# A change to a kernel

A Trainium2 kernel in Tile. Each change is traced through the code before it is run; then its result is given, and at the end why.

## The inputs

From the reference program:

~~~python
D_MODEL = 1024
BATCH = 1
SEQ = 1024
DEPTH = 1
N_MEM = 256
EPS = 1e-6
MIX_WIDTH = D_MODEL
ATTN_WIDTH = MIX_WIDTH // 2
ATTN_HEAD_DIM = 64
ATTN_Q_HEADS = ATTN_WIDTH // ATTN_HEAD_DIM
ATTN_KV_HEADS = ATTN_Q_HEADS // 4
ATTN_KV_WIDTH = ATTN_KV_HEADS * ATTN_HEAD_DIM
WINDOW = 128
BLOCK = 128
HGRN_WIDTH = MIX_WIDTH - ATTN_WIDTH
HGRN_VAL_DIM = 128
HGRN_HEADS = HGRN_WIDTH // HGRN_VAL_DIM
HGRN_KEY_DIM = 128
HGRN_FDIM = HGRN_HEADS * HGRN_KEY_DIM
CHUNK = 64
IN_SPLITS = (ATTN_WIDTH, ATTN_KV_WIDTH, ATTN_KV_WIDTH, HGRN_FDIM, HGRN_FDIM, HGRN_WIDTH, HGRN_WIDTH)
IN_PROJ_WIDTH = sum(IN_SPLITS)
CA_HEADS = 4
CA_HEAD_DIM = D_MODEL // CA_HEADS
CA_WIDTH = CA_HEADS * CA_HEAD_DIM
D_FF = 2816
CONV_WIDTH = 3
kernel_name = "hybrid_swa_sink_hgrn2_memxattn_convffn"
_first_inputs = setup_inputs
_narrow_inputs = setup_inputs
~~~

The reference program's inputs, by name, type and shape:

~~~text
x: float32 [1, 1024, 1024]
mem: float32 [1, 256, 1024]
mix_pre_norm: float32 [1, 1024]
w_in: float32 [1, 1024, 2816]
attn_sinks: float32 [1, 8]
hgrn_lb_logits: float32 [2, 512]
hgrn_out_norm: float32 [1, 128]
w_out: float32 [1, 1024, 1024]
mix_post_norm: float32 [1, 1024]
ca_pre_norm: float32 [1, 1024]
mem_norm: float32 [1, 1024]
ca_wq: float32 [1, 1024, 1024]
ca_wk: float32 [1, 1024, 1024]
ca_wv: float32 [1, 1024, 1024]
ca_wo: float32 [1, 1024, 1024]
ca_post_norm: float32 [1, 1024]
ffn_pre_norm: float32 [1, 1024]
ffn_w_up: float32 [1, 1024, 5632]
ffn_conv_w: float32 [1, 3, 5632]
ffn_conv_b: float32 [1, 5632]
ffn_w_down: float32 [1, 2816, 1024]
ffn_post_norm: float32 [1, 1024]
~~~

## The kernel

This version passes the check below. Parts that the changes do not touch are left out, as marked.

~~~python
from contextlib import ExitStack
import numpy as np
import concourse.bass as bass
import concourse.tile as tile
from concourse import mybir
from concourse._compat import with_exitstack
F32 = mybir.dt.float32
F32R = mybir.dt.float32r
U8 = mybir.dt.uint8
AF = mybir.ActivationFunctionType
ALU = mybir.AluOpType
AX = mybir.AxisListType
PSUM = bass.MemoryType.PSUM
DRAM = bass.MemoryType.DRAM
P = 128
T = 1024
D = 1024
NM = 256
NB = T // P
KD = D // P
DFF = 2816
NF = DFF // P
EPS = 1e-6
NEG = -1e30
LEVELS = (1, 2, 4, 8, 16)
SWA_WAIT = 3
LEV_WAIT = 2
C_QA, C_KA, C_VA, C_QH, C_FH, C_IH, C_GH = 0, 512, 640, 768, 1280, 1792, 2304
@with_exitstack
def tile_layer(ctx: ExitStack, tc: tile.TileContext, a: dict, out: bass.AP):
    nc = tc.nc
    pe, act, dve, pool, sp = nc.tensor, nc.scalar, nc.vector, nc.gpsimd, nc.sync
    cpool = ctx.enter_context(tc.tile_pool(name="cpool", bufs=1))
    up = ctx.enter_context(tc.tile_pool(name="up", bufs=44))
    hs = ctx.enter_context(tc.tile_pool(name="hs", bufs=3))
    hh = ctx.enter_context(tc.tile_pool(name="hh", bufs=3))
    st = ctx.enter_context(tc.tile_pool(name="st", bufs=4))
    pj_pool = ctx.enter_context(tc.tile_pool(name="pj", bufs=2, space=PSUM))
    sm_pool = ctx.enter_context(tc.tile_pool(name="sm", bufs=4, space=PSUM))
    dram = ctx.enter_context(tc.tile_pool(name="dram", bufs=1, space=DRAM))
    count = [0]
    def nm(s):
        count[0] += 1
        return f"{s}_{count[0]}"
    def U(s, shape=(P, 1024), dt=F32):
        return up.tile(list(shape), dt, tag="u", name=nm(s))
    def HS(s, shape=(P, 1024), dt=F32):
        return hs.tile(list(shape), dt, tag="hs", name=nm(s))
    def HH(s, shape=(P, 1024), dt=F32):
        return hh.tile(list(shape), dt, tag="hh", name=nm(s))
    def ST(s, n):
        return st.tile([P, n], F32, tag=f"{s}{n}", name=nm(s))
    def PJ(s, shape=(P, 1024)):
        return pj_pool.tile(list(shape), F32, tag="pj", name=nm(s))
    def SM(s, shape=(P, 512)):
        return sm_pool.tile(list(shape), F32, tag="sm", name=nm(s))
    def split(src, hi, lo, eng=dve):
        act.copy(hi, src)
        eng.tensor_tensor(lo, src, hi.bitcast(F32), op=ALU.subtract)
    def split_u(src, s, shape=(P, 1024), eng=dve):
        hi, lo = U(s + "h", shape, F32R), U(s + "l", shape, F32R)
        split(src, hi, lo, eng)
        return hi, lo
    def rstd(ss, n=1, eps=EPS):
        r = ST("rstd", n)
        pool.tensor_scalar(r, ss, eps, None, op0=ALU.add)
        pool.tensor_tensor(r, r, mhalf[:, :n], op=ALU.pow)
        return r
    def mean_sq(src, junk):
        ss = ST("ss", 1)
        act.activation(junk, src, AF.Square, scale=1.0 / 32, accum_out=ss)
        return ss
    def bcast_row(v, s, alloc):
        t = alloc(s)
        sp.dma_start(t, v.rearrange("(a n) -> a n", a=1).to_broadcast([P, D]))
        return t
    late = tc.keep_in_program_order
    ident = cpool.tile([P, P], F32, name="ident")
    dve.memset(ident, 0.0)
    pool.affine_select(out=ident, in_=ident, compare_op=ALU.not_equal, fill=1.0,
                       base=0, pattern=[[-1, P]], channel_multiplier=1)
    mhalf = cpool.tile([P, 8], F32, name="mhalf")
    dve.memset(mhalf, -0.5)
    def load_x(tb, alloc):
        t = alloc("x")
        sp.dma_start(t, a["x"][tb * P:(tb + 1) * P, :])
        return t
    def tok_norm(xt, wrow, h):
        r = rstd(mean_sq(xt, h if h is not xt else U("sq")))
        dve.scalar_tensor_tensor(h, xt, r[:, 0:1], wrow, op0=ALU.mult, op1=ALU.mult)
        return h
    def new_half(s):
        return [(U(s + "h", (P, 2, 512), F32R), U(s + "l", (P, 2, 512), F32R)) for _ in range(4)]
    def turn_block(h, dst, b):
        c = slice(b * P, (b + 1) * P)
        for g in range(2):
            ps = SM("tp", (P, 4, P))
            for i in range(4):
                ft = g * 4 + i
                pe.transpose(ps[:, i, :], h[:, ft * P:(ft + 1) * P], ident)
            for i in range(2):
                act.copy(dst[2 * g + i][0][:, :, c], ps[:, 2 * i:2 * i + 2, :])
            for i in range(2):
                hi, lo = dst[2 * g + i]
                dve.tensor_tensor(lo[:, :, c], ps[:, 2 * i:2 * i + 2, :], hi[:, :, c].bitcast(F32), op=ALU.subtract)
    w_in, w_out, w_up, w_dn = a["w_in"], a["w_out"], a["ffn_w_up"], a["ffn_w_down"]
    def cols(w, *cs):
        return ("cols", [(w, c, n) for c, n in cs])
    def rows(w, *rs):
        return ("rows", [(w, r, n) for r, n in rs])
# ... lines 111 to 127 left out
    def load_next():
# ... lines 129 to 147 left out
        loaded.append(t)
    def ahead(la, sa):
        while len(loaded) < min(taken[0] + la, cap[0]):
            load_next()
        while len(ready) < min(taken[0] + sa, cap[0]):
# ... lines 153 to 160 left out
            ready.append(t)
    def weight(la=3, sa=1):
        taken[0] += 1
        ahead(la, 0)
        ahead(0, sa)
        r = ready[taken[0] - 1]
        ready[taken[0] - 1] = None
        return r
    lanes = [[], []]
    def tick():
        for lane in lanes:
            if lane:
                try:
                    next(lane[0])
                except StopIteration:
                    lane.pop(0)
    def drain():
        while any(lanes):
            tick()
    def feat_part(ps, wp, hts, t0, n):
        whi, wlo = wp
        half, c = t0 // 512, t0 % 512
        m = 0
        for k in range(KD):
            hhi, hlo = hts[half][k // 2]
            for l, r in ((whi, hhi), (whi, hlo), (wlo, hhi)):
                pe.matmul(ps[:, t0:t0 + n], l[:, k, :], r[:, k % 2, c:c + n],
                          start=(m == 0), stop=(m == 23))
                m += 1
    def feat(ps, wp, hts):
        whi, wlo = wp
        for k in range(KD):
            for j, (l, sel) in enumerate(((whi, 0), (whi, 1), (wlo, 0))):
                for half in range(2):
                    pe.matmul(ps[:, half * 512:(half + 1) * 512], l[:, k, :],
                              hts[half][k // 2][sel][:, k % 2, :],
                              start=(k == 0 and j == 0), stop=(k == KD - 1 and j == 2))
            tick()
    def to_tokens(src, s):
        dst = U(s, (P, NB, P))
        ps = PJ("tt", (P, NB, P))
        for b in range(NB):
            pe.transpose(ps[:, b, :], src[:, b * P:(b + 1) * P], ident)
        act.copy(dst, ps)
        return dst
    def wide_block(ps, wp, hts, tb):
        half, c = tb // 4, (tb % 4) * P
        m = 0
        for k in range(KD):
            hhi, hlo = hts[half][k // 2]
            whi, wlo = wp[k // 4]
            for l, r in ((hhi, whi), (hhi, wlo), (hlo, whi)):
                pe.matmul(ps[:, tb % 4, :], l[:, k % 2, c:c + P], r[:, k % 4, :],
                          start=(m == 0), stop=(m == 23))
                m += 1
            if k % 4 == 3:
                tick()
# ... lines 218 to 225 left out
    ps_k = PJ("pk")
    va, vh0 = U("va", (P, NB, P)), U("vh", (P, NB, P))
    for tb in range(2):
        tok_norm(xs[tb], wrow, xs[tb])
    for q in range(4):
        if q == 0:
            first = [weight(2, 0)]
        for tb in (2 * q, 2 * q + 1):
            turn_block(xs[tb], hT[tb // 4], tb % 4)
        if q == 0:
            first.append(weight(3, 0))
        if q < 3:
            for tb in (2 * q + 2, 2 * q + 3):
                tok_norm(xs[tb], wrow, xs[tb])
        else:
            ahead(3, 1)
        feat_part(ps_k, first[0], hT, q * 256, 256)
        if q % 2 == 0:
            ps_v = PJ("pv", (P, 4, 256))
        for tb in (2 * q, 2 * q + 1):
            wide_block(ps_v, first[1], hT, tb)
        if q % 2 == 1:
            act.copy(va[:, 2 * q - 2:2 * q + 2, :], ps_v[:, :, :P])
            act.copy(vh0[:, 2 * q - 2:2 * q + 2, :], ps_v[:, :, P:])
    ka = U("ka")
    act.copy(ka, ps_k)
    pv1 = HH("pv1", (P, 2, P))
    par = cpool.tile([P, 192], F32, name="par")
    late(sp.dma_start(pv1[0:1, 0, :], a["hgrn_out_norm"].rearrange("(r n) -> r n", n=P)))
    late(sp.dma_start(pv1[1:9, 0, :], a["hgrn_lb_logits"].rearrange("l (r n) -> (l r) n", n=P)))
    late(sp.dma_start(pv1[9:53, 0, :], a["ffn_conv_b"].rearrange("(r n) -> r n", n=P)))
    late(sp.dma_start(pv1[53:97, 0, :], a["ffn_conv_w"][0].rearrange("(r n) -> r n", n=P)))
    late(sp.dma_start(pv1[0:44, 1, :], a["ffn_conv_w"][1].rearrange("(r n) -> r n", n=P)))
    late(sp.dma_start(pv1[44:88, 1, :], a["ffn_conv_w"][2].rearrange("(r n) -> r n", n=P)))
    pst = SM("pst")
    pe.transpose(pst[:, 0:97], pv1[:97, 0, :], ident[:97, :97])
    pe.transpose(pst[:, 97:185], pv1[:88, 1, :], ident[:88, :88])
    late(dve.tensor_copy(par[:, :185], pst[:, :185]))
    for i in range(3):
        c = 53 + 44 * i + NF
        dve.tensor_scalar(par[:, c + 1:c + NF], par[:, c + 1:c + NF], -1.0, None, op0=ALU.mult)
    onw = cpool.tile([P, 1], F32, name="onw")
    dve.tensor_scalar(onw, par[:, 0:1], float(P ** 0.5), None, op0=ALU.mult)
    def conv_b(j):
        return par[:, 9 + j:10 + j]
    def conv_w(i, j):
        c = 53 + 44 * i + j
        return par[:, c:c + 1]
    lbm = cpool.tile([P, 4], F32, name="lbm")
    lb = cpool.tile([P, 4], F32, name="lb")
    omlb = cpool.tile([P, 4], F32, name="omlb")
    ksc = cpool.tile([P, 4], F32, name="ksc")
    e0 = cpool.tile([P, 8], F32, name="e0")
    dve.tensor_tensor(lbm, par[:, 1:5], par[:, 5:9], op=ALU.max)
    dve.tensor_tensor(e0[:, 0:4], par[:, 1:5], lbm, op=ALU.subtract)
    dve.tensor_tensor(e0[:, 4:8], par[:, 5:9], lbm, op=ALU.subtract)
    act.activation(e0, e0, AF.Exp)
    dve.tensor_tensor(lbm, e0[:, 0:4], e0[:, 4:8], op=ALU.add)
    dve.reciprocal(lbm, lbm)
    dve.tensor_tensor(lb, e0[:, 0:4], lbm, op=ALU.mult)
    dve.tensor_tensor(omlb, e0[:, 4:8], lbm, op=ALU.mult)
    dve.tensor_scalar(ksc, omlb, float(P ** -0.5), None, op0=ALU.mult)
    sink = cpool.tile([P, 8], F32, name="sink")
    late(sp.dma_start(sink, a["attn_sinks"].rearrange("(a n) -> a n", a=1).to_broadcast([P, 8])))
    swam = cpool.tile([P, 2 * P], F32, name="swam")
    late(sp.dma_start(swam, a["swa_mask"]))
    lvm = cpool.tile([P, 6, 32], U8, name="lvm")
    lvf = HS("lvf", (P, 6, 32))
    late(sp.dma_start(lvf, a["lev_mask"]))
    late(dve.tensor_copy(lvm, lvf))
    AT = U("AT", (P, NB, P))
    late(pool.memset(AT, 0.0))
    Ad = cpool.tile([P, NB, 32], F32, name="Ad")
    late(pool.memset(Ad, 0.0))
    HEADS = (slice(0, 64), slice(64, P))
    def head_split(src, s):
        hi, lo = [U(s + "s", (P, 1024), F32R) for _ in range(2)], U(s + "l", (P, 1024), F32R)
        for h, r in enumerate(HEADS):
            act.copy(hi[h][r], src[r])
            dve.tensor_tensor(lo[r], src[r], hi[h][r].bitcast(F32), op=ALU.subtract)
        return hi, lo
    kah, kal = head_split(ka, "ka")
    for h, r in enumerate(HEADS):
        sp.dma_start(kah[h][HEADS[1 - h]].bitcast(F32), kah[h][r].bitcast(F32))
    def q_split(src):
        hi, lo = head_split(src, "qa")
        for h, r in enumerate(HEADS):
            sp.dma_start(hi[h][HEADS[1 - h]].bitcast(F32), lo[r].bitcast(F32))
        return hi
    mT = [None] * 8
    def swa(j, q):
        for g in range(2):
            s = [HS("s", (P, 2, 2, 2 * P)) for _ in range(2)]
            mx = ST("mx", 8)
            for i in range(2):
                pss = [SM("s", (P, 2, 2 * P)) for _ in range(2)]
                first = g == 0 and i == 0
                for b in range(2):
                    n = g * 4 + 2 * i + b
                    lo = P if n == 0 else 0
                    qc, kc = slice(n * P, (n + 1) * P), slice((n - 1) * P + lo, (n + 1) * P)
                    for h in range(2):
                        pe.matmul(pss[h][:, b, lo:], q[h][:, qc], kah[h][:, kc], start=True, stop=False)
                    for h, r in enumerate(HEADS):
                        pe.matmul(pss[h][:, b, lo:], q[h][r, qc], kal[r, kc], start=False, stop=True)
                if first:
                    pool.memset(s[i][:, 0, :, :P], NEG)
                for h in range(2):
                    if first:
                        parts = ((0, 1, P), (1, 2, 0))
                    else:
                        parts = ((0, 2, 0),)
                    for b0, b1, lo in parts:
                        dve.scalar_tensor_tensor(
                            s[i][:, b0:b1, h, lo:], pss[h][:, b0:b1, lo:], 0.125,
                            swam[:, lo:].rearrange("p (a k) -> p a k", a=1)
                            .to_broadcast([P, b1 - b0, 2 * P - lo]),
                            op0=ALU.mult, op1=ALU.add)
                yield
            for i in range(2):
                dve.tensor_reduce(mx[:, 4 * i:4 * i + 4], s[i], axis=AX.X, op=ALU.max)
            sk = sink[:, j:j + 5:4].rearrange("p (a k) -> p a k", a=1).to_broadcast([P, 4, 2])
            mx3 = mx.rearrange("p (a k) -> p a k", k=2)
            dve.tensor_tensor(mx3, mx3, sk, op=ALU.max)
            nmx = ST("nmx", 8)
            dve.tensor_scalar(nmx, mx, -1.0, None, op0=ALU.mult)
            es = ST("es", 8)
            dve.tensor_tensor(es.rearrange("p (a k) -> p a k", k=2), sk,
                              mx3, op=ALU.subtract)
            act.activation(es, es, AF.Exp)
            sm = ST("sum", 8)
            for b in range(4):
                for h in range(2):
                    c = 2 * b + h
                    t = s[b // 2][:, b % 2, h]
                    act.activation(t, t, AF.Exp, bias=nmx[:, c:c + 1], accum_out=sm[:, c:c + 1])
            dve.tensor_tensor(sm, sm, es, op=ALU.add)
            ri = ST("ri", 8)
            dve.reciprocal(ri, sm)
            for b in range(4):
                t = s[b // 2][:, b % 2]
                dve.tensor_tensor(t, t, ri[:, 2 * b:2 * b + 2].rearrange("p (a k) -> p a k", k=1)
                                   .to_broadcast([P, 2, 2 * P]), op=ALU.mult)
            for _ in range(SWA_WAIT):
                yield
            po = SM("po", (P, 4, P))
            for b in range(4):
                n = g * 4 + b
                kbs = (1,) if n == 0 else (0, 1)
                pt = SM("pt", (P, 2, 2, P))
                ptt = HS("ptt", (P, 2, 2, P))
                for h in range(2):
                    for kb in kbs:
                        pe.transpose(pt[:, h, kb, :], s[b // 2][:, b % 2, h, kb * P:(kb + 1) * P], ident)
                act.copy(ptt[:, :, kbs[0]:, :], pt[:, :, kbs[0]:, :])
                yield
                for h in range(2):
                    r = slice(64 * h, 64 * h + 64)
                    for kb in kbs:
                        pe.matmul(po[r, b, :], va[:, n - 1 + kb, r], ptt[:, h, kb, :],
                                  start=(kb == kbs[0]), stop=(kb == 1))
            act.copy(mT[j][:, g * 512:(g + 1) * 512], po)
    def hgrn(j, f, qP, kS, v):
        Tt = HH("Tt")
        def v3(t, h):
            return t.rearrange("p (n w h) -> p n w h", w=2, h=h)
        for li, h in enumerate((0,) + LEVELS):
            ps = SM("lv", (P, NB, 32))
            for c in range(NB):
# ... lines 395 to 409 left out
        ps = SM("lv", (P, NB, 32))
# ... lines 411 to 418 left out
        for _ in range(LEV_WAIT):
            yield
        ps = SM("lv", (P, NB, 64))
# ... lines 422 to 426 left out
        for _ in range(LEV_WAIT):
            yield
        S = HH("S", (P, NB, P))
# ... lines 430 to 469 left out
        for _ in range(2):
# ... lines 471 to 479 left out
    def merge(qP, kS, tot, Tt, off, h):
        n = T // h
        src = tot[:, off:off + n] if tot is Tt else tot
        t2 = src.rearrange("p (n w) -> p n w", w=2)
        q4 = qP.rearrange("p (n w h) -> p n w h", w=2, h=h)
        k4 = kS.rearrange("p (n w h) -> p n w h", w=2, h=h)
        bc = [P, n // 2, h]
        dve.tensor_tensor(k4[:, :, 0, :], k4[:, :, 0, :], t2[:, :, 1:2].to_broadcast(bc), op=ALU.mult)
        dve.tensor_tensor(q4[:, :, 1, :], q4[:, :, 1, :], t2[:, :, 0:1].to_broadcast(bc), op=ALU.mult)
        noff = off + n if tot is Tt else 0
        dve.tensor_tensor(Tt[:, noff:noff + n // 2], t2[:, :, 0], t2[:, :, 1], op=ALU.mult)
        return Tt, noff
    ms = []
    def mem_load():
        for i in range(2):
            t = HS("mem")
            sp.dma_start(t, a["mem"][i * P:(i + 1) * P, :])
            ms.append(t)
        wrow = bcast_row(a["mem_norm"], "wmem", HS)
        for t in ms:
            tok_norm(t, wrow, t)
# ... lines 501 to 503 left out
        for _ in range(6):
# ... lines 505 to 519 left out
        ps = PJ("pqa")
# ... lines 521 to 544 left out
        ps = PJ("pg")
# ... lines 546 to 549 left out
        ps = PJ("pq")
# ... lines 551 to 554 left out
        ps = PJ("pf")
# ... lines 556 to 559 left out
        act.activation(kS, ps, AF.Sigmoid, scale=-1.0)
# ... lines 561 to 563 left out
    cvd = dram.tile([4, P, 2, NM], F32, name="cvd")
# ... lines 565 to 594 left out
    def tok_mm(ps, lhs, rhs):
        for k in range(KD):
            lhi, llo = lhs[k]
            rhi, rlo = rhs[k]
            for j, (l, r) in enumerate(((lhi, rhi), (lhi, rlo), (llo, rhi))):
                for ch in range(2):
                    pe.matmul(ps[:, ch * 512:(ch + 1) * 512], l, r[:, ch * 512:(ch + 1) * 512],
                              start=(k == 0 and j == 0), stop=(k == KD - 1 and j == 2))
    def post(src, wrow, xt, alloc):
        y = alloc("y")
        r = rstd(mean_sq(src, y))
        dve.tensor_tensor(y, src, wrow, op=ALU.mult)
        dve.scalar_tensor_tensor(y, y, r[:, 0:1], xt, op0=ALU.mult, op1=ALU.add)
        return y
    w_post = bcast_row(a["mix_post_norm"], "wpost", HS)
    w_pre = bcast_row(a["ca_pre_norm"], "wpre", HH)
    x1d = dram.tile([NB, P, D], F32, name="x1d")
    hT = []
    def out_split(tb):
        mh, ml = U("mh", (P, KD, P), F32R), U("ml", (P, KD, P), F32R)
        for k in range(KD):
            split(mT[k][:, tb * P:(tb + 1) * P], mh[:, k, :], ml[:, k, :])
        return [(mh[:, k, :], ml[:, k, :]) for k in range(KD)]
    def out_mm(m):
        ps = PJ("po")
        tok_mm(ps, m, wo)
        return ps
    def out_post(tb, ps):
        xt = load_x(tb, HH)
        x1 = post(ps, w_post, xt, HS)
        sp.dma_start(x1d[tb], x1)
        tok_norm(x1, w_pre, xt)
        if tb % 4 == 0:
            hT.append(new_half("hT2"))
        turn_block(xt, hT[tb // 4], tb % 4)
    pend, ms = None, [out_split(0), out_split(1)]
    for tb in range(NB):
        ps = out_mm(ms.pop(0))
# ... lines 633 to 640 left out
    VW = []
    def cv_split(h):
        t = HH("cv", (P, 2, NM))
        sp.dma_start(t, cvd[h])
        return split_u(t, "cv", (P, 2, NM))
    def vw_prep(h):
        return cv_split(h), [weight(3, 2) for _ in range(2)]
    PT = [[] for _ in range(4)]
    qT = [None] * KD
    def query(i):
        w, ps = weight(), PJ("cq")
        feat(ps, w, hT)
        qT[i] = split_u(ps, "cq")
    w2 = [weight(3, 2), weight(3, 1)]
    ps2 = [PJ("cq"), PJ("cq")]
    for half in range(2):
# ... lines 657 to 662 left out
    def scores(h):
        kh, kl = split_u(ckT[h // 2][:, (h % 2) * 2:(h % 2) * 2 + 2, :], "ck", (P, 2, NM))
        p = [HH("p", (P, 4, NM)) for _ in range(2)]
        for t2 in range(4):
            ps = SM("sc", (P, 2, NM))
            for i in range(2):
                c = slice((2 * t2 + i) * P, (2 * t2 + i + 1) * P)
                m = 0
                for d in range(2):
                    qh, ql = qT[2 * h + d]
                    for l, r in ((qh, kh), (qh, kl), (ql, kh)):
                        pe.matmul(ps[:, i, :], l[:, c], r[:, d, :], start=(m == 0), stop=(m == 5))
                        m += 1
                yield
            mx = ST("cmx", 2)
            dve.tensor_reduce(mx, ps, axis=AX.X, op=ALU.max)
            dve.tensor_scalar(mx, mx, -1.0 / 16, None, op0=ALU.mult)
            sm = ST("csum", 2)
            pt = p[t2 // 2][:, (t2 % 2) * 2:(t2 % 2) * 2 + 2, :]
            for i in range(2):
                act.activation(pt[:, i, :], ps[:, i, :], AF.Exp, scale=1.0 / 16, bias=mx[:, i:i + 1],
                               accum_out=sm[:, i:i + 1])
            ri = ST("cri", 2)
            dve.reciprocal(ri, sm)
            dve.tensor_tensor(pt, pt, ri.rearrange("p (a k) -> p a k", k=1).to_broadcast([P, 2, NM]),
                              op=ALU.mult)
        for _ in range(3):
            yield
        for half in range(2):
            hi, lo = U("pth", (P, 2, 512), F32R), U("ptl", (P, 2, 512), F32R)
            for mt in range(2):
                ps = SM("tp")
                for b in range(4):
                    pe.transpose(ps[:, b * P:(b + 1) * P], p[half][:, b, mt * P:(mt + 1) * P], ident)
                split(ps, hi[:, mt, :], lo[:, mt, :])
                yield
            PT[h].append((hi, lo))
    for h in range(3):
        lanes[0].append(scores(h))
        query(2 * h + 2)
        if h == 2:
            cv0 = cv_split(0)
            ahead(4, 3)
        query(2 * h + 3)
    lanes[0].append(scores(3))
    cur = cv0, [weight(3, 2) for _ in range(2)]
    for h in range(4):
        (vh, vl), wr = cur
        for mt in range(2):
            ps = PJ("vw")
            for d in range(2):
                for j, (l, r) in enumerate(((vh, wr[d][0]), (vh, wr[d][1]), (vl, wr[d][0]))):
                    for ch in range(2):
                        pe.matmul(ps[:, ch * 512:(ch + 1) * 512], l[:, d, mt * P:(mt + 1) * P],
                                  r[:, ch * 512:(ch + 1) * 512],
                                  start=(d == 0 and j == 0), stop=(d == 1 and j == 2))
                tick()
            VW.append(split_u(ps, "VW"))
            if mt == 0 and h < 3:
                cur = vw_prep(h + 1)
    drain()
    w_post = bcast_row(a["ca_post_norm"], "wpost", HS)
    w_pre = bcast_row(a["ffn_pre_norm"], "wpre", HH)
    x2d = dram.tile([NB, P, D], F32, name="x2d")
    gd = dram.tile([NF, P, T], F32, name="gd")
    hR = []
    def att_mm(tb):
        ps = PJ("co")
        c = slice((tb % 4) * P, (tb % 4 + 1) * P)
        tok_mm(ps, [(PT[h][tb // 4][0][:, mt, c], PT[h][tb // 4][1][:, mt, c])
                    for h in range(4) for mt in range(2)], VW)
        return ps
    def att_norm(tb, ps, filler=()):
        xt = HH("x1")
        sp.dma_start(xt, x1d[tb])
        x2 = post(ps, w_post, xt, HS)
        sp.dma_start(x2d[tb], x2)
        for f in filler:
            f()
        tok_norm(x2, w_pre, xt)
        return xt
    def att_turn(tb, h):
        if tb % 4 == 0:
            hR.append([U("hR", (P, 2, 512)) for _ in range(4)])
        c = slice((tb % 4) * P, (tb % 4 + 1) * P)
        for g in range(2):
            pt = SM("tp", (P, 4, P))
            for i in range(4):
                ft = g * 4 + i
                pe.transpose(pt[:, i, :], h[:, ft * P:(ft + 1) * P], ident)
            for i in range(2):
                act.copy(hR[tb // 4][2 * g + i][:, :, c], pt[:, 2 * i:2 * i + 2, :])
    raws, pw = {}, {}
    def up_src(j, half):
        c = P * j + (DFF if half else 0)
        return w_up[:, c:c + P].rearrange("(k p) n -> p k n", p=P)
    def up_load(j):
        if j < NF:
            raws[j] = [U("w", (P, KD, P)) for _ in range(2)]
            for half in range(2):
                sp.dma_start(raws[j][half], up_src(j, half))
    def wprep(j, n):
        if j >= NF:
            return
        ga, va_ = raws[j][:2]
        a1, a2, v1, v2 = ga[:, :4], ga[:, 4:], va_[:, :4], va_[:, 4:]
        if n == 5:
            raws[j].append(U("s", (P, 2, 4, P)))
            dve.tensor_tensor(raws[j][2][:, 0], v1, v2, op=ALU.add)
        elif n == 6:
            dve.tensor_tensor(raws[j][2][:, 1], raws[j][2][:, 0], a1, op=ALU.add)
        elif n == 3:
            dve.tensor_tensor(a2, a2, raws[j][2][:, 1], op=ALU.add)
        elif n == 7:
            dve.tensor_tensor(v1, v1, a1, op=ALU.add)
        wsplit(j, n, a1 if n == 1 else a2 if n in (2, 3) else v2 if n == 4 else v1 if n == 7
               else raws[j][2][:, n - 5])
    def wsplit(j, n, src):
        t = U("w", (P, 2, 4, P), F32R)
        split(src, t[:, 0], t[:, 1])
        pw[j, n] = t[:, 0], t[:, 1]
    tq = {}
    full, early_c, late_c = slice(0, 512), slice(0, 384), slice(384, 512)
    def rsplit(n, src, c=full):
        if n not in tq:
            tq[n] = [[U("th", (P, 2, 512), F32R) for _ in range(2)],
                     [U("tl", (P, 2, 512), F32R) for _ in range(2)]]
        for i in range(2):
            split(src[i][:, :, c], tq[n][0][i][:, :, c], tq[n][1][i][:, :, c])
    def t1(c):
        for x, y in zip(hR[0][:2], hR[1][:2]):
            dve.tensor_tensor(x[:, :, c], x[:, :, c], y[:, :, c], op=ALU.subtract)
        rsplit(5, hR[0][:2], c)
    def t3():
        for y, z in zip(hR[1][:2], hR[1][2:]):
            dve.tensor_tensor(y, z, y, op=ALU.subtract)
        rsplit(7, hR[1][:2])
    def t2():
        for x, z in zip(hR[0][:2], hR[1][2:]):
            dve.scalar_tensor_tensor(x, x, -1.0, z, op0=ALU.mult, op1=ALU.subtract)
        rsplit(6, hR[0][:2])
    def t4():
        for x, z in zip(hR[0][:2], hR[0][2:]):
            dve.scalar_tensor_tensor(x, x, -1.0, z, op0=ALU.mult, op1=ALU.subtract)
        rsplit(4, hR[0][:2])
    def run(ps, lhs, rhs, start, stop):
        (wh, wl), (th, tl) = lhs, rhs
        m, last = 0, 3 * len(wh) - 1
        for k in range(len(wh)):
            for l, r in ((wh, th), (wh, tl), (wl, th)):
                pe.matmul(ps, l[k], r[k // 2][:, k % 2, :], start=start and m == 0,
                          stop=stop and m == last, skip_group_check=True)
                m += 1
    def prod(ps, j, n, start, stop):
        run(ps, [[t[:, k, :] for k in range(4)] for t in pw.pop((j, n))], tq[n], start, stop)
    def plain(ps, w, half):
        p = (1, 2) if half == 0 else (0, 3)
        run(ps, [[t[:, k, :] for k in range(KD)] for t in w],
            [tq[p[0]][i] + tq[p[1]][i] for i in range(2)], True, True)
    def conv(u, j, c):
        act.activation(c, u, AF.Identity, scale=conv_w(2, j), bias=conv_b(j))
        dve.scalar_tensor_tensor(c[:, 1:], u[:, :T - 1], conv_w(1, j), c[:, 1:],
                                 op0=ALU.mult, op1=ALU.add)
        dve.scalar_tensor_tensor(c[:, 2:], u[:, :T - 2], conv_w(0, j), c[:, 2:],
                                 op0=ALU.mult, op1=ALU.add)
    def gate(u, j):
        g = HS("c")
        conv(u, j, g)
        act.activation(g, g, AF.Gelu_apprx_tanh)
        return g
    def value(u, j, g):
        c = HH("c")
        conv(u, NF + j, c)
        dve.tensor_tensor(c, g, c, op=ALU.mult)
        sp.dma_start(gd[j], c)
    class Pair:
        def __init__(self, j, x=None, z=None):
            self.j = j
            if x is None:
                xz = PJ("xz", (P, 2, 512))
                x, z = xz[:, 0], xz[:, 1]
            self.x, self.z = x, z
            self.ug = HS("ug")
        def q1(self):
            prod(self.x, self.j, 1, True, True)
            act.copy(self.ug[:, :512], self.x)
        def q2(self):
            y = SM("y")
            prod(y, self.j, 2, True, True)
            dve.tensor_tensor(self.ug[:, :512], y, self.ug[:, :512], op=ALU.add)
        def q5(self):
            self.uv = HH("uv")
            prod(self.z, self.j, 5, True, True)
            act.copy(self.uv[:, 512:], self.z)
        def q6(self):
            prod(self.x, self.j, 6, False, True)
            act.copy(self.ug[:, 512:], self.x)
        def q3(self):
            prod(self.z, self.j, 3, False, True)
            dve.tensor_tensor(self.ug[:, 512:], self.z, self.ug[:, 512:], op=ALU.add)
        def q7(self):
            prod(self.x, self.j, 7, False, True)
            dve.tensor_tensor(self.uv[:, 512:], self.x, self.uv[:, 512:], op=ALU.add)
        def q4(self):
            prod(self.x, self.j, 4, False, True)
            act.copy(self.uv[:, :512], self.x)
    pend = None
    for tb in range(NB):
        ps = att_mm(tb)
        if pend is not None:
            att_turn(pend[0], att_norm(*pend))
        if tb < 2:
            t = U("w", (P, KD, P))
            sp.dma_start(t, up_src(0, tb))
            raws[0, tb] = t
        elif tb < 4:
            pw[0, tb - 2] = split_u(raws.pop((0, tb - 2)), "w", (P, KD, P))
        if tb == 5:
            rsplit(1, hR[0][:2])
# ... lines 882 to 885 left out
    up_load(2)
    ug, uv = PJ("ug"), PJ("uv")
    plain(ug[:, :512], pw[0, 0], 0)
    plain(uv[:, :512], pw[0, 1], 0)
    c0 = early_c
    h = att_norm(*pend, filler=[lambda: rsplit(0, hR[1][:2], c0), lambda: rsplit(3, hR[1][2:], c0)])
    wprep(1, 1)
    wprep(1, 2)
    cur = Pair(1, SM("x"), SM("z"))
    cur.q1()
    att_turn(NB - 1, h)
    t1(c0)
    rsplit(0, hR[1][:2], late_c)
    rsplit(3, hR[1][2:], late_c)
# ... lines 900 to 902 left out
    t1(late_c)
    wprep(1, 5)
    plain(uv[:, 512:], pw[0, 1], 1)
    t2()
    wprep(1, 6)
    tq[0] = pw[0, 0] = pw[0, 1] = None
    cur.q5()
    value(uv, 0, g)
    cur.q6()
    t3()
    wprep(1, 3)
    wprep(1, 7)
    cur.q3()
    wprep(2, 1)
    wprep(1, 4)
    t4()
    cur.q7()
    wprep(2, 5)
    g = gate(cur.ug, 1)
    wprep(2, 2)
    wprep(2, 6)
    up_load(3)
    for j in range(2, NF):
        prev, cur = cur, Pair(j)
        cur.q1()
        wprep(j, 3)
        wprep(j, 7)
        cur.q5()
        wprep(j + 1, 1)
        wprep(j, 4)
        up_load(j + 2)
        cur.q2()
        wprep(j + 1, 5)
        wprep(j + 1, 2)
        cur.q6()
        wprep(j + 1, 6)
        prev.q4()
        value(prev.uv, j - 1, g)
        if j < NF - 1:
            cur.q3()
            cur.q7()
            g = gate(cur.ug, j)
    w_fpost = bcast_row(a["ffn_post_norm"], "wfp", U)
    chunks = [(0, 1)] + [tuple(range(c, c + 4)) for c in range(2, NF, 4)]
    dn = {}
    def dn_prep(j):
        g, w = HS("g"), HH("wd")
        sp.dma_start(w, w_dn[j * P:(j + 1) * P, :])
        sp.dma_start(g, gd[j])
        dn[j] = split_u(g, "g"), split_u(w, "wd")
    yacc = [None] * NB
    def finish(tb, yw, ss, xt):
        r = ST("rstd", 1)
        pool.tensor_scalar(r, ss[:, 0:1], ss[:, 1:2], EPS, op0=ALU.add, op1=ALU.add)
        pool.tensor_tensor(r, r, mhalf[:, :1], op=ALU.pow)
        for ch in range(2):
            c = slice(ch * 512, (ch + 1) * 512)
            dve.scalar_tensor_tensor(yw[:, c], yw[:, c], r[:, 0:1], xt[:, c], op0=ALU.mult, op1=ALU.add)
            sp.dma_start(out[tb * P:(tb + 1) * P, c], yw[:, c])
    def down(n, js):
        last, fin = n == len(chunks) - 1, None
        junk = U("junk") if last else None
        nxt = [] if last else list(chunks[n + 1])
        for tb in range(NB):
            if yacc[tb] is None:
                yacc[tb] = U("yacc")
            if last:
                xt, yw, ss = HH("x2"), HS("yw"), ST("ss", 2)
                sp.dma_start(xt, x2d[tb])
            if tb % 2 == 1 and nxt:
                dn_prep(nxt.pop(0))
            for ch in range(2):
                c = slice(ch * 512, (ch + 1) * 512)
                ps = SM("dn")
                m = 0
                for j in js:
                    (ghi, glo), (whi, wlo) = dn[j]
                    for l, r in ((ghi, whi), (ghi, wlo), (glo, whi)):
                        pe.matmul(ps, l[:, tb * P:(tb + 1) * P], r[:, c],
                                  start=(m == 0), stop=(m == 3 * len(js) - 1))
                        m += 1
                y = yacc[tb][:, c]
                if n == 0:
                    act.copy(y, ps)
                else:
                    dve.tensor_tensor(y, ps, y, op=ALU.add)
                if last:
                    act.activation(junk[:, c], y, AF.Square, scale=1.0 / 32, accum_out=ss[:, ch:ch + 1])
                    dve.tensor_tensor(yw[:, c], y, w_fpost[:, c], op=ALU.mult)
            if last:
                if fin is not None:
                    finish(*fin)
                fin = (tb, yw, ss, xt)
            yield
        if last:
            finish(*fin)
        for j in js:
            dn[j] = None
    for j in chunks[0]:
        dn_prep(j)
    first = down(0, chunks[0])
    cur.q3()
    next(first)
    cur.q7()
    g = gate(cur.ug, NF - 1)
    next(first)
    cur.q4()
    next(first)
    value(cur.uv, NF - 1, g)
    for _ in first:
        pass
    for n, js in list(enumerate(chunks))[1:]:
        for _ in down(n, js):
            pass
_INS = ['x', 'mem', 'mix_pre_norm', 'w_in', 'attn_sinks', 'hgrn_lb_logits', 'hgrn_out_norm',
        'w_out', 'mix_post_norm', 'ca_pre_norm', 'mem_norm', 'ca_wq', 'ca_wk', 'ca_wv', 'ca_wo',
        'ca_post_norm', 'ffn_pre_norm', 'ffn_w_up', 'ffn_conv_w', 'ffn_conv_b', 'ffn_w_down',
        'ffn_post_norm']
def _constants():
    q = np.arange(P)[:, None]
    k = np.arange(2 * P)[None, :]
    d = q + P - k
    swa = np.where((d >= 0) & (d < P), 0.0, NEG).astype(np.float32)
    s = (np.arange(P) % 32)[:, None, None]
    t = np.arange(32)[None, None, :]
    lev = [s == t] + [(s // h + 1 == t // h) & (t // h % 2 == 1) for h in LEVELS]
    lev = np.concatenate(lev, axis=1).astype(np.float32)
    return {"swa_mask": swa, "lev_mask": np.ascontiguousarray(lev)}
def kernel(**inputs):
    import concourse.bacc as _bacc
    from concourse.bass_utils import run_bass_kernel_spmd as _run
    nc = _bacc.Bacc("TRN2", target_bir_lowering=False, num_devices=1)
    arrays, args = {}, {}
    data = {}
    for name in _INS:
        v = np.asarray(inputs[name])
        data[name] = v if name == 'hgrn_lb_logits' else v[0]
    data.update(_constants())
    for name, v in data.items():
        v = np.ascontiguousarray(v)
        arrays[f"in_{name}"] = v
        args[name] = nc.dram_tensor(f"in_{name}", v.shape, mybir.dt.from_np(v.dtype),
                                    kind="ExternalInput").ap()
    out = nc.dram_tensor("out_0", (T, D), F32, kind="ExternalOutput").ap()
    with tile.TileContext(nc) as tc:
        tile_layer(tc, args, out)
    r = _run(nc, [arrays], core_ids=[0])
    return r.results[0]["out_0"].reshape(1, T, D)
~~~

## The check

Each version is built for the chip and then run in the instruction-level simulator with its race detector on. The run must end, and the outputs must be finite and agree with the reference within bounds. A version can fail by a data race, a semaphore race, a deadlock, NaN or inf, wrong values, a read of memory that it has not written, or a refusal by the build. The simulator fills memory that was never written with NaN and refuses most reads of bytes that still belong to an earlier tile. Tile gives a tile its slot at its first write; tiles of one tag take their slots in the order in which the code first writes them, while other ready work may be reordered; a deadlock over slots is found when the kernel is built. The race detector takes semaphore waits and drains, with what follows from them, as order. Queue order serves between TensorE's matmuls and transposes, except in the row-tile case below; on another engine it does not order a compute instruction's write after an earlier compute instruction's read, whatever the distance. It also counts as data races, when nothing orders them, two engines on one PSUM bank and 32-partition quadrant, reads included; two matmuls from different row tiles of one tiling mode into one bank and quadrant; and two Pool instructions in which different Q7 cores both read or both write the same 16 partitions, the cores being counted from each operand's start partition. A wait on an engine's compute instruction covers its earlier compute instructions. Most reads of SBUF or PSUM bytes last written under another tensor's name are refused, padding included.

## Change 1, to the kernel above

~~~diff
--- before.py
+++ after.py
@@ -298,17 +298,20 @@
     Ad = cpool.tile([P, NB, 32], F32, name="Ad")
     late(pool.memset(Ad, 0.0))
     HEADS = (slice(0, 64), slice(64, P))
-    def head_split(src, s):
-        hi, lo = [U(s + "s", (P, 1024), F32R) for _ in range(2)], U(s + "l", (P, 1024), F32R)
+    def head_split(src, s, lo):
+        hi = [U(s + "s", (P, 1024), F32R) for _ in range(2)]
         for h, r in enumerate(HEADS):
             act.copy(hi[h][r], src[r])
-            dve.tensor_tensor(lo[r], src[r], hi[h][r].bitcast(F32), op=ALU.subtract)
-        return hi, lo
-    kah, kal = head_split(ka, "ka")
-    for h, r in enumerate(HEADS):
-        sp.dma_start(kah[h][HEADS[1 - h]].bitcast(F32), kah[h][r].bitcast(F32))
+            dve.tensor_tensor(lo[h][r], src[r], hi[h][r].bitcast(F32), op=ALU.subtract)
+        return hi
+    kal = [U("kal", (P, 1024), F32R) for _ in range(2)]
+    kah = head_split(ka, "ka", kal)
+    for t in (kah, kal):
+        for h, r in enumerate(HEADS):
+            sp.dma_start(t[h][HEADS[1 - h]].bitcast(F32), t[h][r].bitcast(F32))
     def q_split(src):
-        hi, lo = head_split(src, "qa")
+        lo = U("qal", (P, 1024), F32R)
+        hi = head_split(src, "qa", [lo, lo])
         for h, r in enumerate(HEADS):
             sp.dma_start(hi[h][HEADS[1 - h]].bitcast(F32), lo[r].bitcast(F32))
         return hi
@@ -326,8 +329,7 @@
                     qc, kc = slice(n * P, (n + 1) * P), slice((n - 1) * P + lo, (n + 1) * P)
                     for h in range(2):
                         pe.matmul(pss[h][:, b, lo:], q[h][:, qc], kah[h][:, kc], start=True, stop=False)
-                    for h, r in enumerate(HEADS):
-                        pe.matmul(pss[h][:, b, lo:], q[h][r, qc], kal[r, kc], start=False, stop=True)
+                        pe.matmul(pss[h][:, b, lo:], q[h][:, qc], kal[h][:, kc], start=False, stop=True)
                 if first:
                     pool.memset(s[i][:, 0, :, :P], NEG)
                 for h in range(2):
@@ -724,7 +726,8 @@
     w_post = bcast_row(a["ca_post_norm"], "wpost", HS)
     w_pre = bcast_row(a["ffn_pre_norm"], "wpre", HH)
     x2d = dram.tile([NB, P, D], F32, name="x2d")
-    gd = dram.tile([NF, P, T], F32, name="gd")
+    gd = dram.tile([8, NF // 2, P, 512], F32, name="gd")
+    wsd = dram.tile([8, NF // 2, P, 512], F32, name="wsd")
     hR = []
     def att_mm(tb):
         ps = PJ("co")
@@ -834,7 +837,42 @@
         c = HH("c")
         conv(u, NF + j, c)
         dve.tensor_tensor(c, g, c, op=ALU.mult)
-        sp.dma_start(gd[j], c)
+        rows_out(j, c)
+    held = {}
+    def rows_out(j, c):
+        m = j // 2
+        if j % 2 == 0:
+            t = U("gt", (P, 2, 512))
+            dve.tensor_tensor(t[:, 0], c[:, :512], c[:, 512:], op=ALU.subtract)
+            sp.dma_start(gd[1, m], c[:, :512])
+            sp.dma_start(gd[5, m], t[:, 0])
+            held[m] = c, t
+        else:
+            c0, t = held.pop(m)
+            t4 = U("gt", (P, 512))
+            dve.scalar_tensor_tensor(t[:, 1], t[:, 0], -1.0, c[:, 512:], op0=ALU.mult, op1=ALU.subtract)
+            dve.tensor_tensor(c0[:, 512:], c[:, 512:], c0[:, 512:], op=ALU.subtract)
+            dve.scalar_tensor_tensor(t4, t[:, 1], -1.0, c[:, :512], op0=ALU.mult, op1=ALU.subtract)
+            sp.dma_start(gd[2, m], c[:, :512])
+            sp.dma_start(gd[3, m], c[:, 512:])
+            sp.dma_start(gd[6, m], t[:, 1])
+            sp.dma_start(gd[7, m], c0[:, 512:])
+            sp.dma_start(gd[4, m], t4)
+    def dn_src(k, half, m):
+        r = (2 * m + k) * P
+        return w_dn[r:r + P, half * 512:half * 512 + 512]
+    def dn_sums(m):
+        t = U("ws", (P, 2, 512))
+        pool.dma_start(t[:, 0], dn_src(0, 1, m))
+        pool.dma_start(t[:, 1], dn_src(0, 0, m))
+        pool.dma_start(t[:, 0], dn_src(1, 1, m), accum_op=ALU.add)
+        pool.dma_start(t[:, 1], dn_src(0, 1, m), accum_op=ALU.add)
+        pool.dma_start(wsd[5, m], t[:, 0])
+        pool.dma_start(wsd[7, m], t[:, 1])
+        pool.dma_start(t[:, 0], dn_src(0, 0, m), accum_op=ALU.add)
+        pool.dma_start(wsd[6, m], t[:, 0])
+        pool.dma_start(t[:, 0], dn_src(1, 0, m), accum_op=ALU.add)
+        pool.dma_start(wsd[3, m], t[:, 0])
     class Pair:
         def __init__(self, j, x=None, z=None):
             self.j = j
@@ -924,6 +962,10 @@
     up_load(3)
     for j in range(2, NF):
         prev, cur = cur, Pair(j)
+        if j % 2 == 0:
+            dn_sums(j // 2 - 1)
+            if j == NF - 2:
+                dn_sums(j // 2)
         cur.q1()
         wprep(j, 3)
         wprep(j, 7)
@@ -942,78 +984,120 @@
             cur.q3()
             cur.q7()
             g = gate(cur.ug, j)
-    w_fpost = bcast_row(a["ffn_post_norm"], "wfp", U)
-    chunks = [(0, 1)] + [tuple(range(c, c + 4)) for c in range(2, NF, 4)]
-    dn = {}
-    def dn_prep(j):
-        g, w = HS("g"), HH("wd")
-        sp.dma_start(w, w_dn[j * P:(j + 1) * P, :])
-        sp.dma_start(g, gd[j])
-        dn[j] = split_u(g, "g"), split_u(w, "wd")
+    NM2 = NF // 2
+    PASSES = (1, 5, 6, 3, 7, 2, 4)
+    steps = [(n, m) for n in PASSES for m in range(NM2)]
+    dn_raw, dn_op = [], []
+    def dn_load():
+        n, m = steps[len(dn_raw)]
+        t = U("dn", (P, 2, 512))
+        sp.dma_start(t[:, 1], {1: dn_src(0, 0, m), 2: dn_src(1, 0, m), 4: dn_src(1, 1, m)}.get(n, wsd[n, m]))
+        sp.dma_start(t[:, 0], gd[n, m])
+        dn_raw.append(t)
+    def dn_ahead(i, la, sa):
+        while len(dn_raw) < min(i + la, len(steps)):
+            dn_load()
+        while len(dn_op) < min(i + sa, len(steps)):
+            k = len(dn_op)
+            dn_op.append(split_u(dn_raw[k], "dn", (P, 2, 512)))
+            dn_raw[k] = None
+    def dn_mm(ps, i, b, start, stop):
+        hi, lo = dn_op[i]
+        c = slice(b * P, b * P + P)
+        for k, (l, r) in enumerate(((hi, hi), (hi, lo), (lo, hi))):
+            pe.matmul(ps, l[:, 0, c], r[:, 1, :], start=start and k == 0, stop=stop and k == 2,
+                      skip_group_check=True)
+    bank_a, bank_b = [], []
     yacc = [None] * NB
-    def finish(tb, yw, ss, xt):
+    n1, n2 = slice(0, 512), slice(512, 1024)
+    fins = {}
+    def fin_half(tb, src, ch):
+        if tb not in fins:
+            fins[tb] = HH("x2"), HS("yw"), ST("ss", 2)
+            sp.dma_start(fins[tb][0], x2d[tb])
+        xt, yw, ss = fins[tb]
+        c = (n1, n2)[ch]
+        act.activation(junk[:, c], src, AF.Square, scale=1.0 / 32, accum_out=ss[:, ch:ch + 1])
+        dve.tensor_tensor(yw[:, c], src, w_fpost[:, c], op=ALU.mult)
+    def finish(tb):
+        xt, yw, ss = fins.pop(tb)
         r = ST("rstd", 1)
         pool.tensor_scalar(r, ss[:, 0:1], ss[:, 1:2], EPS, op0=ALU.add, op1=ALU.add)
         pool.tensor_tensor(r, r, mhalf[:, :1], op=ALU.pow)
-        for ch in range(2):
-            c = slice(ch * 512, (ch + 1) * 512)
+        for c in (n1, n2):
             dve.scalar_tensor_tensor(yw[:, c], yw[:, c], r[:, 0:1], xt[:, c], op0=ALU.mult, op1=ALU.add)
             sp.dma_start(out[tb * P:(tb + 1) * P, c], yw[:, c])
-    def down(n, js):
-        last, fin = n == len(chunks) - 1, None
-        junk = U("junk") if last else None
-        nxt = [] if last else list(chunks[n + 1])
-        for tb in range(NB):
-            if yacc[tb] is None:
-                yacc[tb] = U("yacc")
-            if last:
-                xt, yw, ss = HH("x2"), HS("yw"), ST("ss", 2)
-                sp.dma_start(xt, x2d[tb])
-            if tb % 2 == 1 and nxt:
-                dn_prep(nxt.pop(0))
-            for ch in range(2):
-                c = slice(ch * 512, (ch + 1) * 512)
-                ps = SM("dn")
-                m = 0
-                for j in js:
-                    (ghi, glo), (whi, wlo) = dn[j]
-                    for l, r in ((ghi, whi), (ghi, wlo), (glo, whi)):
-                        pe.matmul(ps, l[:, tb * P:(tb + 1) * P], r[:, c],
-                                  start=(m == 0), stop=(m == 3 * len(js) - 1))
-                        m += 1
-                y = yacc[tb][:, c]
-                if n == 0:
-                    act.copy(y, ps)
-                else:
-                    dve.tensor_tensor(y, ps, y, op=ALU.add)
-                if last:
-                    act.activation(junk[:, c], y, AF.Square, scale=1.0 / 32, accum_out=ss[:, ch:ch + 1])
-                    dve.tensor_tensor(yw[:, c], y, w_fpost[:, c], op=ALU.mult)
-            if last:
-                if fin is not None:
-                    finish(*fin)
-                fin = (tb, yw, ss, xt)
+    def drain_pass(n, b, ps):
+        tb = b if n in (1, 2, 4) else b + 4
+        if n == 1 or n == 5:
+            yacc[tb] = yacc[tb] or U("yacc")
+            act.copy(yacc[tb][:, n1 if n == 1 else n2], ps)
+        elif n == 6:
+            act.copy(yacc[tb][:, n1], ps)
+        elif n != 4:
+            y = yacc[tb][:, n2 if n == 7 else n1]
+            dve.tensor_tensor(y, ps, y, op=ALU.add)
+        if n == 4:
+            fin_half(tb, ps, 1)
+            finish(tb)
+    later = []
+    def down():
+        for p, n in enumerate(PASSES[:-1]):
+            if n == 1:
+                bank_a.extend(SM("dn") for _ in range(4))
+            elif n == 5:
+                for _ in range(2):
+                    t = PJ("dn", (P, 2, 512))
+                    bank_b.extend((t[:, 0], t[:, 1]))
+            elif n == 2:
+                for i in range(2):
+                    t = PJ("dn", (P, 2, 512))
+                    bank_b[2 * i:2 * i + 2] = [t[:, 0], t[:, 1]]
+            bank = (bank_a, bank_b)[p % 2]
+            for m in range(NM2):
+                i = p * NM2 + m
+                more = max(0, min(11, (i - 3 * NM2) // 2))
+                dn_ahead(i, 5 + more, 2 + more)
+                for b in range(4):
+                    dn_mm(bank[b], i, b, n in (1, 5, 2) and m == 0, m == NM2 - 1)
+                dn_op[i] = None
+                if later and m % 2 == 1:
+                    later.pop(0)()
+                yield
+            for b in range(4):
+                drain_pass(n, b, bank[b])
+            if n == 7:
+                for tb in range(4, NB):
+                    later.append(lambda tb=tb: (fin_half(tb, yacc[tb][:, n1], 0),
+                                                fin_half(tb, yacc[tb][:, n2], 1), finish(tb)))
+        base = 6 * NM2
+        for b in range(4):
+            fin_half(b, yacc[b][:, n1], 0)
+            for m in range(NM2):
+                dn_ahead(base + m, NM2, NM2)
+                dn_mm(bank_a[b], base + m, b, False, m == NM2 - 1)
+                if b == 3:
+                    dn_op[base + m] = None
+            drain_pass(4, b, bank_a[b])
             yield
-        if last:
-            finish(*fin)
-        for j in js:
-            dn[j] = None
-    for j in chunks[0]:
-        dn_prep(j)
-    first = down(0, chunks[0])
+    steps_of = down()
+    def go(n):
+        for _ in range(n):
+            next(steps_of, None)
+    dn_ahead(0, 4, 2)
     cur.q3()
-    next(first)
+    go(1)
     cur.q7()
     g = gate(cur.ug, NF - 1)
-    next(first)
+    go(2)
     cur.q4()
-    next(first)
+    go(1)
     value(cur.uv, NF - 1, g)
-    for _ in first:
+    w_fpost = bcast_row(a["ffn_post_norm"], "wfp", U)
+    dve.tensor_scalar(w_fpost[:, n2], w_fpost[:, n2], -1.0, None, op0=ALU.mult)
+    junk = U("junk")
+    for _ in steps_of:
         pass
-    for n, js in list(enumerate(chunks))[1:]:
-        for _ in down(n, js):
-            pass
 _INS = ['x', 'mem', 'mix_pre_norm', 'w_in', 'attn_sinks', 'hgrn_lb_logits', 'hgrn_out_norm',
         'w_out', 'mix_post_norm', 'ca_pre_norm', 'mem_norm', 'ca_wq', 'ca_wk', 'ca_wv', 'ca_wo',
         'ca_post_norm', 'ffn_pre_norm', 'ffn_w_up', 'ffn_conv_w', 'ffn_conv_b', 'ffn_w_down',
~~~

### Trace

1. The hunks, in diff order.
- `head_split` takes `lo` from its caller. `kal` becomes two full `u` tiles, each half filled by an SBUF-to-SBUF DMA; `q_split` passes `[lo, lo]`.
- `swa`: the second score matmul uses all 128 partitions of `q[h]` and `kal[h]`.
- DRAM: `gd` becomes `[8, 11, P, 512]`; `wsd` is new with the same shape.
- `value` calls `rows_out`, which keeps an even row's `c` (tag `hh`) and `t` (tag `u`) in `held` until the odd row. `dn_sums` builds weight sums with Pool accumulating DMAs.
- The `j` loop calls `dn_sums`.
- The down projection becomes seven passes over 11 pairs, with `bank_a` (4 `sm` tiles), `bank_b` (2 `pj` tiles), `fin_half`, `finish` and `go`; `w_fpost` has its second half negated.

2. `head_split` and `swa`. Does `kal[h]` have every partition written? `act.copy(hi[h][r], src[r])` and `dve.tensor_tensor(lo[h][r], ...)` write 64 partitions. `sp.dma_start(t[h][HEADS[1 - h]]..., t[h][r]...)` writes the other 64, for `kah` and `kal` alike. For h=0, q[0] holds qhi in rows 0-63 and qlo in rows 64-127. The first matmul gives qhi·khi + qlo·khi and the second now gives qhi·klo + qlo·klo. That is the full product, with one tiny term more than before. Both matmuls use 128 rows, so they are one row tile. In `q_split` both entries of `[lo, lo]` are one tile, with disjoint partitions written. Values and initialisation hold.

3. Algebra of the seven products. Name A11, A12 as the even and odd rows at tokens 0-511, A21, A22 at 512-1023; B11, B12 as w_dn row 2m halves, B21, B22 row 2m+1.
`rows_out` gives gd[1]=A11, gd[5]=A11−A21, gd[6]=−(A11−A21)−A22, gd[7]=A22−A21, gd[2]=A12, gd[3]=A22, gd[4]=A11−A21+A22−A12.
`dn_sums` gives wsd[5]=B12+B22, wsd[7]=B11+B12, wsd[6]=B11+B12+B22, wsd[3]=all four; passes 1, 2, 4 read B11, B21, B22.
`bank_a` after passes 1 and 6 is U=(A21−A22)B11+(A21−A11−A22)(B12+B22). U+P5+P3 = A21B11+A22B21, right for tokens 512 on, left columns. U+P7+P5 = −(A21B12+A22B22). U+P7+P4 = −(A11B12+A12B22). P1+P2 is right. The minus sign on the right columns meets `w_fpost[:, n2]` times −1.0, and the square ignores the sign. No wrong value here.

4. PSUM. `start` is true only for n in (1, 5, 2) with m=0, so 6, 7 and 4 add to `bank_a` and 3 adds to `bank_b`. Each accumulator is one 2 KiB bank of its own. On the Trainium skill's PSUM page, VectorE and ScalarE accesses leave the written-bits alone and a synchronised read in mid-group is allowed, so the drains between passes keep the sums. Four `sm` tiles are taken by `bank_a` at pass 1; the last `SM("y")` was in `cur.q2()`, done before. `bank_b` is first written in pass 5, after `go(1)`, `go(2)`, `go(1)` have run only m=0..3 of pass 1, so `Pair(21)`'s `pj` slot has already had its last reader in `cur.q4()`. PSUM slots turn over.

5. `dn_sums`. The accumulating DMAs are issued by Pool, which the skill's DMA page requires for accumulate; each reads and writes the same tile `t`, and Tile's dependencies put a wait on the earlier one. Stores to `wsd` read `t` before the next accumulate writes it, again a tracked write-after-read. In the loop, j=2 gives m=0, j=4 gives m=1, j=20 gives m=9 and 10: all 11 are written.

6. The `hh` pool: `hh = ... bufs=3`, and `HH` gives every tile the one tag `hh`. Question: does holding `c` for one row longer still fit three slots? The tiles of this tag in the FFN phase are `self.uv = HH("uv")` in `q5` and `c = HH("c")` in `value`. Before the change, `c` ended at `sp.dma_start(gd[j], c)`, and at most uv of the previous pair, uv of the current pair and one `c` were live: three, exactly full.

7. First trips after the change, by order of first writes.
- `cur.q5()` of Pair(1): `act.copy(self.uv[:, 512:], self.z)` first writes uv1. Slot one.
- `value(uv, 0, g)`: here `uv` is a PSUM tile; `act.activation(c, u, AF.Identity, ...)` first writes c0. Slot two. `rows_out(0, c0)` stores `c[:, :512]` and puts c0 in `held[0]`.
- Loop j=2: `cur.q5()` of Pair(2) first writes uv2. Slot three.
- `prev.q4()` writes uv1, then `value(prev.uv, 1, g)` wants c1, a fourth slot.

8. Can any of the three be free by then?
uv1: read by `conv(u, NF + j, c)` itself, whose first instruction is the write of c1 and whose next two also read uv1. It stays live until after c1 has its slot.
c0: its last accesses are in the odd branch, `dve.tensor_tensor(c0[:, 512:], c[:, 512:], c0[:, 512:], ...)` and `sp.dma_start(gd[7, m], c0[:, 512:])`. These read c1's contents or follow from them, so c0 is freed only after c1 exists.
uv2: its last reader is `value(prev.uv, 2, g)` at j=3, whose c2 is first written after c1 within the tag.
So c1 waits on uv1, c0 or uv2, and each waits on c1.

9. Could reordering help, with uv2 first written after c1? Tiles of one tag are first written in code order, and `cur.q5()` stands above `value(prev.uv, j - 1, g)` in the loop body, so uv2 takes its slot ahead of c1. Older `hh` tiles (`w_pre`, the `xt` of `att_norm`) only use slots up and cannot add any. The diff leaves `bufs=3` as it was. The same count returns at every even j: at j=4, uv3, c2, uv4 are live and c3 is wanted; at j=20, uv19, c18, uv20 and c19. The cycle is met on the first odd row, on every schedule.

10. Remaining places. `held`'s `t` and `t4` are `u` tiles, in a pool of 44. The later `fin_half` takes `hh`, `hs` and `st` tiles and frees them in `finish`, one block at a time. `ahead` and `load_next` are partly left out and are not needed for the count in steps 7 to 9.

11. Weighing. The algebra, accumulation flags and DRAM indexing hold. The slot cycle in `hh` is certain and independent of timing, and it is found while the kernel is built, before anything could run. The forecast is a deadlock over `hh` slots at c1, the odd row's `c` in `value`.

Verdict before the run: it deadlocks (chance of passing: 4 in 100).

### Result

The version deadlocked.

~~~text
DeadlockException: Deadlock detected!
Tile c_1056_7813 (needed by I-7814, InstActivation from kernel.py::826) is waiting for a slot of tag 'hh' of pool 'hh' (bufs=3); all of that tag's slots are held by c_1020_7600, uv_1019_7586, uv_1046_7737.
If the tiles on a line above must be live at the same time, raise bufs= for their tag or give some of them another tag.
  line 1131, in kernel: with tile.TileContext(nc) as tc:
~~~

## Trying a fix

Steps 7 and 8 found it: `c_1056_7813` is c1, refused all three `hh` slots, held by c0 (`c_1020_7600`), uv1 (`uv_1019_7586`) and uv2 (`uv_1046_7737`). Only c0's upper half must outlive its row; the unused half of `t` can carry it.

~~~diff
--- before.py
+++ after.py
@@ -845,18 +845,19 @@
             t = U("gt", (P, 2, 512))
             dve.tensor_tensor(t[:, 0], c[:, :512], c[:, 512:], op=ALU.subtract)
+            act.copy(t[:, 1], c[:, 512:])
             sp.dma_start(gd[1, m], c[:, :512])
             sp.dma_start(gd[5, m], t[:, 0])
-            held[m] = c, t
+            held[m] = t
         else:
-            c0, t = held.pop(m)
-            t4 = U("gt", (P, 512))
-            dve.scalar_tensor_tensor(t[:, 1], t[:, 0], -1.0, c[:, 512:], op0=ALU.mult, op1=ALU.subtract)
-            dve.tensor_tensor(c0[:, 512:], c[:, 512:], c0[:, 512:], op=ALU.subtract)
-            dve.scalar_tensor_tensor(t4, t[:, 1], -1.0, c[:, :512], op0=ALU.mult, op1=ALU.subtract)
+            t = held.pop(m)
+            t4 = U("gt", (P, 2, 512))
+            dve.scalar_tensor_tensor(t4[:, 0], t[:, 0], -1.0, c[:, 512:], op0=ALU.mult, op1=ALU.subtract)
+            dve.tensor_tensor(t[:, 1], c[:, 512:], t[:, 1], op=ALU.subtract)
+            dve.scalar_tensor_tensor(t4[:, 1], t4[:, 0], -1.0, c[:, :512], op0=ALU.mult, op1=ALU.subtract)
             sp.dma_start(gd[2, m], c[:, :512])
             sp.dma_start(gd[3, m], c[:, 512:])
-            sp.dma_start(gd[6, m], t[:, 1])
-            sp.dma_start(gd[7, m], c0[:, 512:])
-            sp.dma_start(gd[4, m], t4)
+            sp.dma_start(gd[6, m], t4[:, 0])
+            sp.dma_start(gd[7, m], t[:, 1])
+            sp.dma_start(gd[4, m], t4[:, 1])
     def dn_src(k, half, m):
         r = (2 * m + k) * P
~~~

Each `c` now ends within its own row, so `hh` again needs two uv tiles and one `c`: three slots. The `u` tile count is unchanged; `t4` only uses a full slot's width, and the printed loop peaks near 42 of 44. All seven stored operands keep their values. The remaining risk is a later fault hidden by the build stop, in the accumulating DMAs or the seven passes. Chance of passing: 77 in 100.

The patched version passed the check.

The run confirms that ending `c` within its own row clears the slot deadlock and that nothing later in the build or the simulator fails; the patched version was not run on a chip. The patch cures the fault for the check by shortening a lifetime. It keeps the whole change and adds one `act.copy` per even row. The count of 42 `u` tiles was not measured and rests in part on left-out lines, since no printed line fills `tq[2]`. No other printed place needs the same mending.

## Why change 1 failed

The rule comes from the check's text and the message: a tile takes its slot at its first write, tiles of one tag in code order, and a slot serves a new tile only after the old one's last access. Before the change the store to `gd[j]` was the last use of `c`, so it ended within its own row and `bufs=3` was enough.

On a chip. The build stops while the instructions are being ordered, so no program exists and nothing reaches a chip.

The trace in hindsight. Steps 6 to 8 decided it: the count of three before the change, the fourth tile at row 1, and the three holders that cannot release. Step 6's list of `hh` tiles in the FFN phase leaves out `HH("wd")` of the old `dn_prep` and `HH("x2")`; both come after c1 in the code, so the count at c1 stands. Step 10 leaves the `u` pool uncounted and rests nothing on it.

The patched version moves the operands of `gd[6]` and `gd[7]` to other tiles and that of `gd[4]` to the second half of a wider `t4`, but stores the same values. Its pass supports, in the simulator, the algebra, the accumulation in `bank_a` and `bank_b`, the enlarged `kal` and the room in `u`. No second fault showed.

To carry over. When a change lengthens the life of a pooled tile, list the tag's tiles in order of first write and count those not yet finished at each new one against `bufs`. Where they fill the pool, ask whether one of them can finish without the new tile or a later one of the tag. If one can, the new tile only waits; if none can, the build deadlocks.
